# A change to a kernel

A Trainium2 kernel in raw Bass. Each change is traced through the code before it is run; then its result is given, and at the end why.

## The inputs

From the reference program:

~~~python
D_MODEL = 1024
BATCH = 1
SEQ = 512
DEPTH = 2
DEC_BATCH = 8
DEC_SEQ = 1
PAST_LEN = 2048
PAGE_SIZE = 128
MIX_HALF = D_MODEL // 2
SC_WIDTH = MIX_HALF
SC_K = 3
GLA_HEADS = 4
GLA_DV = MIX_HALF // GLA_HEADS
GLA_DK = GLA_DV // 2
GLA_RANK = 16
GLA_TAU = 16.0
GLA_CHUNK = 16
FOX_HEADS = 8
FOX_HD = MIX_HALF // FOX_HEADS
Q_BLOCK = 128
FOX_BIAS_LO = 3.0
FOX_BIAS_HI = 12.0
CF_WIDTH = MIX_HALF
CF_K = 31
D_FF = ((8 * D_MODEL + 3 * 256 - 1) // (3 * 256)) * 256
DN_ALPHA = (2 * DEPTH) ** 0.25
DN_BETA = (8 * DEPTH) ** -0.25
EPS = 1e-5
AB_SPLITS = (SC_WIDTH, SC_WIDTH, SC_WIDTH, GLA_HEADS * GLA_DK, GLA_HEADS * GLA_DK, GLA_HEADS * GLA_DV, GLA_HEADS * GLA_DV, GLA_RANK)
CD_SPLITS = (FOX_HEADS * FOX_HD, FOX_HEADS * FOX_HD, FOX_HEADS * FOX_HD, FOX_HEADS, CF_WIDTH, CF_WIDTH)
F32 = jnp.float32
kernel_name = 'hybrid_conv_gla_fox_conformer_step'
~~~

The reference program's inputs, by name, type and shape:

~~~text
x_prompt: float32 [1, 512, 1024]
x_sample: float32 [8, 1, 1024]
state_conv_a: float32 [8, 2, 512]
state_gla: float32 [8, 4, 64, 128]
cache_k: float32 [160, 128, 8, 64]
cache_v: float32 [160, 128, 8, 64]
cache_logf: float32 [160, 128, 8]
state_conv_d: float32 [8, 30, 512]
page_table: int32 [8, 16]
ab_w_in: float32 [1024, 3088]
ab_conv_w: float32 [3, 512]
gla_w_gate2: float32 [16, 256]
gla_b_gate: float32 [256]
gla_norm_g: float32 [128]
ab_w_out: float32 [1024, 1024]
cd_w_in: float32 [1024, 2568]
fox_b_f: float32 [8]
cf_conv_w: float32 [31, 512]
cf_conv_b: float32 [512]
cf_ln_g: float32 [512]
cf_ln_b: float32 [512]
cd_w_out: float32 [1024, 1024]
ffn_w_in: float32 [2, 1024, 5632]
ffn_w_out: float32 [2, 2816, 1024]
ln_g: float32 [2, 2, 1024]
ln_b: float32 [2, 2, 1024]
~~~

## The kernel

This version passes the check below. Parts that the changes do not touch are left out, as marked.

~~~python
from contextlib import ExitStack
import numpy as np
import concourse.bass as bass
from concourse import mybir
F32 = mybir.dt.float32
F32R = mybir.dt.float32r
BF16 = mybir.dt.bfloat16
I32 = mybir.dt.int32
ALU = mybir.AluOpType
ACT = mybir.ActivationFunctionType
AX = mybir.AxisListType.X
P = 128
D = 1024
KD = D // P
TP = 512
TS = 8
T = TP + TS
HT = T // 2
TX = T + 2
NB = 8
# ... lines 21 to 32 left out
GC = TP // P
LEVELS = 7
CF_TAPS = 31
D_SAMPLE_STEPS = 8
RAW = 4
SPLIT = 2
TILES_AB = 24
# ... lines 40 to 59 stand in the diff
    _n += _w
PARAM_COLS = _n
# ... lines 62 to 64 left out
def bass_hybrid_step(nc, A, O):
    with ExitStack() as ctx:
        base = (nc.sbuf_base + 31) // 32 * 32
        def at(name, shape, offset, dt=F32):
            return nc.alloc_sbuf_tensor_at(name, shape, dt, offset=base + offset)
        def sem(name):
            return ctx.enter_context(nc.semaphore(name))
        TB = T * 4
        x = at("x", [P, KD, T], 0)
        o_xs = KD * TB
        xh = at("xh", [P, KD, TX], o_xs, F32R)
        xl = at("xl", [P, KD, TX], o_xs + KD * TX * 4, F32R)
        o_w = o_xs + 2 * KD * TX * 4
        SLOT = HALF_KF * P
# ... lines 79 to 81 left out
        o_z = o_w + (RAW + 2 * SPLIT) * SLOT * 4
# ... lines 83 to 90 left out
        par = keep("par", [P, PARAM_COLS])
# ... lines 92 to 99 left out
        wgb = keep("wgb", [P, TILES_CD, 2])
# ... lines 101 to 105 left out
        small_a = keep("small_a", [P, 64])
        small_b = keep("small_b", [P, 64])
        small_c = keep("small_c", [P, 64])
        small_d = keep("small_d", [P, 64])
        tiny = keep("tiny", [P, 16])
        u_sample = keep("u_sample", [P, 4, TS])
        past = keep("past", [P, 4 * NB])
        self_p = keep("self_p", [P, 64])
        eps_c = keep("eps_c", [P, 1])
# ... lines 115 to 118 left out
        ident = con[:, 0:128]
        ones = con[:, 128:256]
# ... lines 121 to 135 left out
        pj = at("pj", [P, TILES_AB, T], o_z)
        mh_ab = at("mh_ab", [P, KD, T], o_z, F32R)
        ml_ab = at("ml_ab", [P, KD, T], o_z + 16 * TB, F32R)
        o_g = o_z + TILES_AB * TB
        attn = at("attn", [P, GC * 4, P], o_g)
        vtok = at("vtok", [P, GC, 512], o_g + 8192)
# ... lines 142 to 144 left out
        kwtok = at("kwtok", [P, GC, 256], o_xs)
        gla_s = at("gla_s", [P, GC, 2, P], o_xs + 4096)
        sam_q = at("sam_q", [P, NB, 2, 32], o_g + 28672)
# ... lines 148 to 161 stand in the diff
        U_PAD = CF_TAPS - 1
# ... lines 163 to 170 left out
        conv_hi = at("conv_hi", [P, 4, T], o_z + CD_A * TB, F32R)
        conv_lo = at("conv_lo", [P, 4, T], o_z + CD_GATE * TB, F32R)
        fox_hi = at("fox_hi", [P, 4, T], o_k, F32R)
        fox_lo = at("fox_lo", [P, 4, T], o_z + CD_Q * TB, F32R)
        lf_later = at("lf_later", [P, PAGES, 64], o_d)
        w_f = at("w_f", [P, 32 * KD + P], o_z + CD_K * TB)
        frow = [at(f"frow{i}", [P, T], o) for i, o in enumerate((o_gate_t, o_gate_t + TB, o_d + 8448, o_d + 8448 + TB,
                                                                 o_d + 8448 + 2 * TB))]
        left_rows = at("left_rows", [P, TP], o_gate_t, BF16)
        right_rows = [at("right_rows0", [P, TP], o_gate_t + TB, BF16), at("right_rows1", [P, TP], o_d + 8448 + TB, BF16)]
# ... lines 181 to 196 left out
        ps = ctx.enter_context(nc.psum_tensor("ps", [P, 8, 512], F32))
        x_in = [sem(f"x_in{i}") for i in range(5)]
        par_in = sem("par_in")
# ... lines 200 to 228 left out
        cd_scaled, cd_done = sem("cd_scaled"), sem("cd_done")
# ... lines 230 to 236 left out
        logf_sent = sem("logf_sent")
# ... lines 238 to 244 stand in the diff
        attn_zero = sem("attn_zero")
        kw_diff, kw_exp, kw_ready, kw_turned, kw_tok = (sem(n) for n in ("kw_diff", "kw_exp", "kw_ready", "kw_turned", "kw_tok"))
        kv_sum, state_c, o_sum, o_copied = (sem(n) for n in ("kv_sum", "state_c", "o_sum", "o_copied"))
        sam_decay, sam_decayed, vsam_turned, vsam_copied, vb_sum, vb_used, sam_state, sq_staged, sam_rows, sam_o = (
            sem(n) for n in ("sam_decay", "sam_decayed", "vsam_turned", "vsam_copied", "vb_sum", "vb_used", "sam_state", "sq_staged", "sam_rows", "sam_o"))
        rms_squared, token_sum, rms_std, root_ready, root_cast, g_silu, conv_y, y_ab = (
            sem(n) for n in ("rms_squared", "token_sum", "rms_std", "root_ready", "root_cast", "g_silu", "conv_y", "y_ab"))
# ... lines 252 to 263 left out
        s_ready_all, m_diag, m_cast, s_shifted, p_all, l_part, l_sum, pv_all = (
            sem(n) for n in ("s_ready_all", "m_diag", "m_cast", "s_shifted", "p_all", "l_part", "l_sum", "pv_all"))
        u_ready, d_tap, d_sampled, y_cd = (sem(n) for n in ("u_ready", "d_tap", "d_sampled", "y_cd"))
        m_part, m_rows, r_ready, past_copied, l_copied = (
            sem(n) for n in ("m_part", "m_rows", "r_ready", "past_copied", "l_copied"))
# ... lines 269 to 271 left out
        PH = {}
        s0 = t0 = 0
        for name, slots, tiles in (("ab_in", 24, 24), ("ab_out", 8, 16), ("f0_in", 44, 44), ("f0_out", 16, 8),
                                   ("cd_in", 20, 20), ("cd_out", 8, 16), ("f1_in", 44, 44), ("f1_out", 16, 8)):
# ... lines 276 to 279 left out
        def halves(ap):
            return ap.rearrange("p (h n) -> p h n", h=2)
        @block.sync
        def _(sp):
# ... lines 284 to 332 left out
            def page_slots(first, behind):
                for u in range(first, behind):
                    if u % 4 == 0:
                        of_batch[0] = page_ids(u // 4 % NB * PAGES)
                    cache = A["cache_kt"] if u < 4 * NB else A["cache_v"]
                    sp.wait_ge(pages_free, u + 1)
                    for g in range(4):
                        sp.dma_start(pages[:, u % 4, g, :], cache[bass.ds(of_batch[0][4 * (u % 4) + g], 1)].rearrange("o p n -> p (o n)"))\
                          .then_inc(page_in[u % 4], 16)
            of_batch, issued = [None], 0
            for m in range(TILES_CD - 8 + SPLIT):
                count = 2 if m < 4 else KEYS_BEHIND[m + 2]
# ... lines 345 to 354 stand in the diff
            with sp.Fori(0, 11) as i:
# ... lines 356 to 366 left out
        def _(act):
            own = [0]
            def link(ins):
                own[0] += 1
                ins.then_inc(act_own, 1)
                act.wait_ge(act_own, own[0])
# ... lines 373 to 535 left out
            for k in range(KD):
                if k < 2:
                    act.wait_ge(w_first_in[k], 16)
                    nc.scalar.activation(wh[:, 0, 512 * k:512 * k + 512], raw[:, 0, 512 * k:512 * k + 512], ACT.Copy)\
                        .then_inc(w_first_hi, 1)
                act.wait_ge(x_in[k if k < 2 else 1 + k // 2], 16)
                split_rows(xh, x[:, k, :], k)
# ... lines 543 to 550 stand in the diff
            act.wait_ge(setup, 2)
            def level_exps(levels):
                for l in levels:
                    act.wait_ge(lv_diff, l + 1)
                    nc.scalar.activation(gdiff[:, l % 2], gdiff[:, l % 2], ACT.Exp, scale=1.0 / 16.0).then_inc(lv_exp, 1)
            def linear_attention(i):
                if i == 0:
                    act.wait_ge(z_sum, 1)
                    for t in range(2):
                        last = nc.scalar.activation(halves(zpre[:, t, :]), ps[:, 4 + 2 * t:6 + 2 * t, 0:HT], ACT.Identity,
                                                    bias=par[:, PARAM_AT["b_gate"] + t:PARAM_AT["b_gate"] + t + 1])
# ... lines 562 to 611 left out
            def outputs_of(two):
                act.wait_ge(o_sum, two + 1)
                for c in (2 * two, 2 * two + 1):
                    at_ = 256 * (c % 2)
# ... lines 616 to 618 left out
                act.wait_ge(o_copied, two + 1)
                cols = slice(256 * two, 256 * two + 256)
# ... lines 621 to 627 stand in the diff
                    outputs_of(0)
# ... lines 629 to 635 stand in the diff
                    deviations_of(1)
# ... lines 637 to 649 left out
            def forget_gates():
# ... lines 651 to 654 left out
                nc.scalar.activation(frow[3][:], frow[2][:], ACT.Exp, scale=-1.0).then_inc(f_log, 1)
            def shifted(i, j, done, func=ACT.Identity):
                act.wait_ge(cd_scaled, done + 1)
# ... lines 658 to 666 stand in the diff
                nc.scalar.activation(score_rows[:], ps[:, 5 + 2 * part, :], ACT.Copy).then_inc(ks_copied, 1)
            def cached_exps(part):
                act.wait_ge(s_shifted, part + 1)
                nc.scalar.activation(s_all[:, 4 * part:4 * part + 4], s_all[:, 4 * part:4 * part + 4], ACT.Exp).then_inc(p_all, 1)
# ... lines 671 to 686 left out
            def at_slot(i, j):
                if (i, j) == (4, 3):
                    exps(0)
                if i == 0:
# ... lines 691 to 694 left out
                    else:
# ... lines 696 to 712 stand in the diff
# ... lines 713 to 747 left out
            def evacuate(pair):
                act.wait_ge(pv_done, 4 * pair + 4)
                nc.scalar.activation(pj2[:, CD_Q + pair, 0:TP], ps[:, 4, :], ACT.Copy).then_inc(o_evac, 1)
            for n in range(STEPS):
# ... lines 752 to 754 left out
# ... lines 755 to 761 stand in the diff
            evacuate(3)
            act.wait_ge(o_evac, 4)
            act.wait_ge(y_cd, 1)
# ... lines 765 to 918 left out
        def _(pe):
# ... lines 920 to 1080 left out
            def diagonal_scores(part):
                pe.wait_ge(lv_kept, LEVELS - 1 + part)
                for u in range(8):
                    h2, hp, c = u % 2, u // 2 % 2, 2 * part + u // 4
                    r0, place = 64 * h2, 2 * (c % 2) + hp
# ... lines 1086 to 1090 left out
            def linear_attention(i):
                if i == 0:
                    pe.wait_ge(r_copied, 1)
# ... lines 1094 to 1100 stand in the diff
                    pe.wait_ge(z_log, 1)
# ... lines 1102 to 1144 left out
            def attention_inside(i, j):
# ... lines 1146 to 1156 left out
                    diagonal_scores(0)
# ... lines 1158 to 1169 stand in the diff
                pe.wait_ge(kw_ready, 1)
# ... lines 1171 to 1176 left out
            def chunk_states():
                pe.wait_ge(kw_tok, 1)
                pe.wait_ge(v_tok, 1)
# ... lines 1180 to 1190 stand in the diff
                        for h2 in range(2):
                            h = 2 * hp + h2
                            mm = nc.tensor.matmul(ps[:, 4 + 2 * two + h2, at_:at_ + P], vtok[:, c, P * h:P * h + P],
                                                  attn[:, 8 * h2 + 2 * c + hp, :], start=True, stop=c == 0)
                        for h2 in range(2):
                            r0 = 64 * h2
# ... lines 1197 to 1200 left out
            def sums_of(two):
# ... lines 1202 to 1224 stand in the diff
                elif m == 1:
# ... lines 1226 to 1256 left out
            def turn_scores(part):
                pe.wait_ge(ks_copied, part + 1)
                pe.wait_ge(s_ready_all, part)
                for s in range(4):
                    mm = nc.tensor.transpose(ps[:, 6, P * s:P * s + P], score_rows[:, P * s:P * s + P], ident)
                mm.then_inc(kt_done, 1)
            def scores(n):
# ... lines 1264 to 1275 left out
                for h2 in range(2):
                    r0 = 64 * h2 + 32 * (pair % 2)
# ... lines 1278 to 1282 left out
            def key_slots(i, j):
# ... lines 1284 to 1290 stand in the diff
                    key_slot(u)
                first = sum(VALUES_BEHIND.get(t, 0) for t in range(m))
# ... lines 1293 to 1304 left out
                if i == 2 and j % 2 == 0:
# ... lines 1306 to 1319 stand in the diff
                if s == 0:
# ... lines 1321 to 1337 left out
            def maxima_turned(part, bank):
                pe.wait_ge(m_part, part + 1)
                nc.tensor.transpose(ps[0:32, bank, P:2 * P], small_a[:, 32 * part:32 * part + 32], ident).then_inc(m_rows, 1)
# ... lines 1341 to 1391 left out
            def value_sums(part):
                pe.wait_ge(v_masked, part + 1)
                for pair in range(4):
                    mm = nc.tensor.matmul(ps[:, 5 + 2 * part, 4 * pair:4 * pair + 4], v_rows[:, P * pair:P * pair + P],
                                          batch_of, start=True, stop=True)
                mm.then_inc(pv_all, 1)
# ... lines 1398 to 1422 left out
            for n in range(STEPS):
# ... lines 1424 to 1431 stand in the diff
                turned(n)
                for _ in range(STEP_VALUES[n]):
                    value_slot(used)
                    used += 1
# ... lines 1436 to 1444 stand in the diff
            product("f1_in", split=5 * KD, ln=3)
# ... lines 1446 to 1464 left out
        def _(dve):
            own = [0]
            V = nc.vector
            def link(ins):
                own[0] += 1
                ins.then_inc(dve_own, 1)
                dve.wait_ge(dve_own, own[0])
# ... lines 1472 to 1475 left out
            def copy_tile(name, dst, m, j):
                dve.wait_ge(slot_used, m + (SPLIT + PH[name][0] + 1))
                V.tensor_copy(dst[:, bass.ds(m, 1), :].rearrange("p o (h n) -> p (o h) n", h=2), acc(j))\
                    .then_inc(acc_free[j % 2], 1)
            def copy_tiles(name, dst, first, behind):
                with dve.Fori(first // 2, behind // 2) as i:
                    for j in range(2):
                        copy_tile(name, dst, i * 2 + j, j)
# ... lines 1484 to 1594 left out
            def normalise_last(idx):
# ... lines 1596 to 1606 left out
                dve.wait_ge(ln_std, LN_OF[idx] + 1)
# ... lines 1608 to 1614 stand in the diff
            def rest_rows(src, lo):
                for k in range(KD):
                    dve.wait_ge(x_hi, lo + k + 1)
                    V.tensor_tensor(xl[:, k, 0:T], src(k), xh[:, k, 0:T].bitcast(F32), ALU.subtract).then_inc(x_split, 1)
# ... lines 1619 to 1672 left out
            link(V.memset(q_wide[:], 0.0))
# ... lines 1674 to 1686 stand in the diff
            link(V.scalar_tensor_tensor(out=loga[:], in0=zpre[:], scalar=0.0, in1=zexp[:], op0=ALU.min, op1=ALU.subtract))
            dve.sem_inc(log_a, 1)
# ... lines 1689 to 1695 stand in the diff
# ... lines 1696 to 1732 left out
            copy_tile("ab_in", pj, 8, 0)
# ... lines 1734 to 1795 left out
                        copy_tile("ab_in", pj, 4 * i + j, j)
# ... lines 1797 to 1854 left out
            def gate_of(two):
                dve.wait_ge(rms_squared, 1 if two == 2 else two + 2)
                link(V.tensor_tensor(gla_o[:, :, tokens(two)], gla_o[:, :, tokens(two)], pj[:, AB_G:AB_G + 4, tokens(two)], ALU.mult))
            def sample_normed():
                dve.wait_ge(rms_std, 1)
                link(V.reciprocal(rms_sq[:, :, TP:T], rms_sq[:, :, TP:T]))
                V.scalar_tensor_tensor(out=gla_o[:, :, TP:T], in0=gla_o[:, :, TP:T], scalar=par_of("norm_g", 1),
# ... lines 1862 to 1870 stand in the diff
# ... lines 1871 to 1889 left out
            for h in range(4):
                dve.wait_ge(x_hi, KD + 5 + h)
                V.tensor_tensor(ml_ab[:, 4 + h, :], gla_o[:, h, :], mh_ab[:, 4 + h, :].bitcast(F32), ALU.subtract).then_inc(x_split, 1)
# ... lines 1893 to 1895 left out
# ... lines 1896 to 1903 stand in the diff
                return pj2[:, CD_GROUPS[m // 4] + m % 4, :]
            def taken(m):
                dve.wait_ge(slot_used, m + (SPLIT + PH["cd_in"][0] + 1))
                V.tensor_copy(wgb[:, m, :], ps[:, 2 * (m % 2) + 1, HT:HT + 2]).then_inc(wgb_ready, 1)
# ... lines 1908 to 1910 left out
                V.scalar_tensor_tensor(out=halves(tile_of(m)), in0=halves(mean[:]), scalar=wgb[:, m, 0:1], in1=acc(m),
                                       op0=ALU.mult, op1=ALU.subtract).then_inc(acc_free[m % 2], 1)
            def of_rows(m):
                dst = tile_of(m)
# ... lines 1915 to 1921 stand in the diff
# ... lines 1922 to 1986 left out
            def add_decay(part):
                dve.wait_ge(kt_done, part + 1)
                four = slice(4 * part, 4 * part + 4)
                V.tensor_tensor(s_all[:, four, :, 0:PAGES].rearrange("p b h g -> p (b h) g"),
                                ps[:, 6, :].rearrange("p (g c) -> p c g", c=32),
                                decay[:, four].rearrange("p b h g -> p (b h) g"), ALU.add).then_inc(s_ready_all, 1)
# ... lines 1993 to 2001 stand in the diff
                    link(last)
                    last = V.memset(upad_flat[:, (t + 1) * U_ROW:(t + 1) * U_ROW + U_PAD], 0.0)
                own[0] += 1
                last.then_inc(dve_own, 1)
                dve.wait_ge(dve_own, own[0])
# ... lines 2007 to 2016 stand in the diff
                    else:
                        dve.wait_ge(d_tap, tap_of[t])
                        ins = V.scalar_tensor_tensor(out=out, in0=upad[:, t, j:j + TP], scalar=wd[:, t, j:j + 1], in1=out,
                                                     op0=ALU.mult, op1=ALU.add)
                    ins.then_inc(d_tap, 1)
                    taps_issued[0] += 1
                    tapped[t], tap_of[t] = j + 1, taps_issued[0]
            sa = s_all[:].rearrange("p b h g -> p (b h) g")
            def maxima(part):
                dve.wait_ge(s_ready_all, part + 1)
                V.tensor_reduce(small_a[:, 32 * part:32 * part + 32], sa[:, 32 * part:32 * part + 32], AX, ALU.max).then_inc(m_part, 1)
            def maxima_diagonal(part, bank):
                dve.wait_ge(m_rows, part + 1)
                link(V.tensor_reduce(small_c[0:32, 0:1], ps[0:32, bank, P:2 * P], AX, ALU.max))
                V.tensor_scalar(small_b[0:32, 0:32], ident[0:32, 0:32], small_c[0:32, 0:1], None, ALU.mult).then_inc(m_diag, 1)
# ... lines 2032 to 2036 left out
            def stage_p(b):
                if b >= 2:
                    dve.wait_ge(pages_free, 4 * b + 32)
                    past_at = 8 * ((b - 2) % 4)
                    V.memset(p_blocks[:, b % 2, :, past_at:past_at + 8], 0.0)
                at_ = 8 * (b % 4)
                V.tensor_copy(p_blocks[:, b % 2, :, at_:at_ + 8],
                              s_all[:, b:b + 1, :, 0:PAGES].rearrange("p o h g -> p g (o h)")).then_inc(p_staged, 1)
# ... lines 2045 to 2054 left out
            def inverse_sum(n):
                b = n % 2 * 2
                dve.wait_ge(exp_done, n + 1)
                V.reciprocal(tiny[:, 8 + b:10 + b], tiny[:, 4 + b:6 + b]).then_inc(r_ready, 1)
            for i in range(1, 5):
                for j in range(4):
                    taken(4 * i + j)
                    of_rows(4 * i + j)
# ... lines 2063 to 2070 stand in the diff
                    if (i, j) == (1, 1):
                        dve.wait_ge(later_sum, 1)
                        V.tensor_copy(decay[:].rearrange("p b h g -> p g (b h)"),
                                      ps[:, 6:8, :].rearrange("p k (g n) -> p (k g) n", g=8)).then_inc(decay_ready, 1)
# ... lines 2075 to 2107 stand in the diff
                    dve.wait_ge(pv_all, part)
                V.tensor_tensor(v_rows[:].rearrange("p (h d) -> p h d", h=8),
                                ps[:, 5 + 2 * part, :].rearrange("p (h d) -> p h d", h=8),
                                pick[:, :, None].to_broadcast([P, 8, 64]), ALU.mult).then_inc(v_masked, 1)
            def keep_past(part):
                dve.wait_ge(pv_all, part + 1)
                V.tensor_copy(past[:, 16 * part:16 * part + 16].rearrange("p (b a) -> p b a", a=4),
                              ps[:, 5 + 2 * part, 0:16].rearrange("p (a b) -> p b a", a=4)).then_inc(past_copied, 1)
# ... lines 2116 to 2129 left out
                last.then_inc(cv_centered, 1)
# ... lines 2131 to 2145 stand in the diff
                elif n == 6:
                    cached_inverse()
                if n == 9:
                    keep_past(0)
# ... lines 2150 to 2156 stand in the diff
                taps(max(0, STEP_TAPS[n] - 3), 4)
# ... lines 2158 to 2177 stand in the diff
                V.tensor_tensor(fox_lo[:, k, :], pj2[:, CD_Q + k, :], fox_hi[:, k, :].bitcast(F32), ALU.subtract).then_inc(x_split, 1)
# ... lines 2179 to 2209 left out
def _chunks(a):
    return np.moveaxis(a.reshape((a.shape[0] // P, P) + a.shape[1:]), 0, 1)
def _slots(w, blocks):
    parts = w.shape[0] // (P * blocks)
    w = w.reshape(parts, blocks, P, w.shape[1] // P, P)
    return np.ascontiguousarray(w.transpose(3, 0, 2, 1, 4)).reshape(-1, P, blocks * P)
# ... lines 2216 to 2249 left out
def kernel(x_prompt, x_sample, state_conv_a, state_gla, cache_k, cache_v, cache_logf, state_conv_d, page_table,
# ... lines 2251 to 2256 left out
    def arr(a):
        return np.asarray(a)
    arrays = {}
# ... lines 2260 to 2263 left out
    arrays["w_ab_in"] = _slots(np.concatenate([v, q, k, cg, hv, bg, g], 1), KD)
# ... lines 2265 to 2271 stand in the diff
        arrays[f"w_f{l}_in"] = _slots(wi, KD)
        arrays[f"w_f{l}_out"] = _slots(arr(ffn_w_out)[l], HALF_KF)
    par = np.zeros((P, PARAM_COLS), np.float32)
    def put(name, a, rows=slice(0, P)):
        a = np.asarray(a)
        a = a.reshape(a.shape[0], -1)
        par[rows, PARAM_AT[name]:PARAM_AT[name] + a.shape[1]] = a
# ... lines 2279 to 2283 left out
    put("cf_lb", _chunks(arr(cf_ln_b)))
# ... lines 2285 to 2292 stand in the diff
    arrays["consts"], arrays["imask"] = _constants()
# ... lines 2294 to 2325 left out
~~~

## The check

Each version is built for the chip and then run in the instruction-level simulator with its race detector on. The run must end, and the outputs must be finite and agree with the reference within bounds. A version can fail by a data race, a semaphore race, a deadlock, NaN or inf, wrong values, a read of memory that it has not written, or a refusal by the build. The simulator fills memory that was never written with NaN and refuses most reads of bytes that still belong to an earlier tile.

## Change 1, to the kernel above

~~~diff
--- before.py
+++ after.py
@@ -40,20 +40,22 @@
 TILES_CD = 20
 AB_V, AB_Q, AB_K, AB_CG, AB_HV, AB_BG, AB_G = 0, 4, 6, 8, 12, 16, 20
 CD_Q, CD_K, CD_V, CD_GATE, CD_A = 0, 4, 8, 12, 16
-CD_GROUPS = (CD_Q, CD_GATE, CD_A, CD_K, CD_V)
+CD_GROUPS = (CD_Q, CD_GATE, CD_K, CD_GATE, CD_V)
+GATE_TILES = (4, 6, 12, 14)
+TILES_GATED = {1: (0, 1, 1, 2), 2: (2, 2, 2, 2), 3: (2, 3, 3, 4), 4: (4, 4, 4, 4)}
 STEPS = 16
-TAPS_BESIDE = {(1, 2): 5, (1, 3): 3, (2, 0): 7, (2, 1): 5, (2, 2): 7, (2, 3): 5, (3, 0): 2, (3, 1): 4, (3, 2): 1, (3, 3): 6, (4, 0): 6, (4, 1): 7, (4, 2): 3, (4, 3): 3}
+TAPS_BESIDE = {(1, 2): 5, (1, 3): 3, (2, 0): 7, (2, 1): 7, (2, 2): 7, (2, 3): 7, (3, 0): 3, (3, 1): 1, (3, 2): 1, (3, 3): 3, (4, 0): 6, (4, 1): 7, (4, 2): 4, (4, 3): 3}
 STEP_TAPS = (5, 5, 5, 4, 5, 5, 4, 5, 4, 5, 4, 5, 4, 0, 0, 0)
 CONV_AT = 13
 UNIT_TILES = (3, 0, 2, 1)
-KEYS_BEHIND = {5: 4, 6: 2, 7: 2, 8: 3, 9: 2, 10: 2, 11: 3, 12: 2, 13: 2, 14: 3, 15: 2, 16: 2, 17: 3}
-VALUES_BEHIND = {18: 2, 19: 3}
+KEYS_BEHIND = {5: 4, 6: 2, 7: 3, 8: 2, 9: 3, 10: 2, 11: 3, 12: 2, 13: 3, 14: 2, 15: 3, 16: 3}
+VALUES_BEHIND = {17: 2, 18: 3, 19: 3}
 VALUES_AHEAD = 2
-STEP_VALUES = (1, 2, 1, 3, 1, 2, 1, 3, 1, 2, 1, 3, 1, 2, 1, 0)
-QUERY_BESIDE = {7: 2, 8: 3, 10: 4, 12: 5, 13: 6, 15: 7}
-STAGED_IN = {0: 2, 2: 3, 4: 4, 6: 5, 8: 6, 10: 7}
+STEP_VALUES = (1, 2, 1, 3, 1, 2, 1, 3, 1, 2, 1, 3, 1, 0, 0, 0)
+QUERY_BESIDE = {6: 2, 8: 3, 10: 4, 11: 5, 13: 6, 14: 7}
+STAGED_IN = {0: 3, 2: 4, 4: 5, 6: 6, 8: 7}
 _PARAMS = [("ln_gb", 64), ("conv_a", 12), ("conv_d", 124), ("cf_b", 4), ("cf_g", 4), ("cf_lb", 4),
-           ("b_gate", 2), ("norm_g", 1), ("b_f", 1), ("w_r", 128), ("w_gate2", 256)]
+           ("b_gate", 2), ("norm_g", 1), ("b_f", 1), ("w_r", 256), ("w_gate2", 256)]
 PARAM_AT, _n = {}, 0
 for _name, _w in _PARAMS:
     PARAM_AT[_name] = _n
@@ -148,14 +150,13 @@
         sam_copy = at("sam_copy", [P, 512], o_g + 30720)
         gla_kv = at("gla_kv", [P, NB, 2, P], o_z + AB_V * TB)
         rms_sq = at("rms_sq", [P, 4, T], o_z + AB_Q * TB)
+        roots = at("roots", [P, 2, 256], o_g + 16384)
         gdiff = at("gdiff", [P, 2, 2, TP], o_g + 16384)
         zpre = at("zpre", [P, 2, T], o_g)
         zexp = at("zexp", [P, 2, T], o_g + 16384)
-        r_t = at("r_t", [16, T], o_g + 24576)
+        r_t = at("r_t", [P, T], o_g + 24576)
         gcum = at("gcum", [P, 2, TP], o_g + 24576)
         loga = at("loga", [P, 2, T], o_g + 28672)
-        wr_hi = at("wr_hi", [P, 240], o_z + (AB_G + 3) * TB, F32R)
-        wr_lo = at("wr_lo", [P, 240], o_z + (AB_G + 3) * TB + 960, F32R)
         qk = [at("qk0", [P, 2, TP], o_lf_pages), at("qk1", [P, 2, TP], o_gate_t)]
         vsam = at("vsam", [NB, 512], o_rstd)
         pj2 = at("pj2", [P, TILES_CD, T], o_z)
@@ -238,7 +239,7 @@
         conv_sent = sem("conv_sent")
         table_clamped = sem("table_clamped")
         w_first_in = [sem(f"w_first_in{h}") for h in range(2)]
-        w_first_hi, w_first_lo, wr_rounded, wr_rest = (sem(n) for n in ("w_first_hi", "w_first_lo", "wr_rounded", "wr_rest"))
+        w_first_hi, w_first_lo = (sem(n) for n in ("w_first_hi", "w_first_lo"))
         r_sum, r_copied, z_sum, z_log, log_a = (sem(n) for n in ("r_sum", "r_copied", "z_sum", "z_log", "log_a"))
         v_turned, v_tok = sem("v_turned"), sem("v_tok")
         lv_diff, lv_exp, lv_qk, lv_scores, lv_kept = (sem(n) for n in ("lv_diff", "lv_exp", "lv_qk", "lv_scores", "lv_kept"))
@@ -345,10 +346,11 @@
                 page_slots(issued, issued + count)
                 issued += count
                 weight_slot("cd_in" if m < TILES_CD - 8 else "cd_out", 2 + m // 4 if m < TILES_CD - 8 else 0, m % 4)
-            page_slots(issued, 4 * NB + 9)
+            beside = 4 * NB + 4 + sum(VALUES_BEHIND.values())
+            page_slots(issued, beside)
             sp.wait_ge(slot_used, SPLIT + PH["cd_in"][0] + TILES_CD)
             sp.dma_start(conv_state[:], A["conv_d_state"]).then_inc(state_in, 16)
-            page_slots(4 * NB + 9, 8 * NB)
+            page_slots(beside, 8 * NB)
             for j in range(SPLIT, RAW):
                 weight_slot("cd_out", 0, j)
             weights("cd_out", 1)
@@ -543,8 +545,6 @@
             act.wait_ge(w_landed[1], 16)
             nc.scalar.activation(wh[:, 1, 0:KD * P], raw[:, 1, 0:KD * P], ACT.Copy).then_inc(w_first_hi, 1)
             act.wait_ge(par_in, 16)
-            a = PARAM_AT["w_r"]
-            nc.scalar.activation(wr_hi[:], par[:, a:a + 240], ACT.Copy).then_inc(wr_rounded, 1)
             act.wait_ge(con_in, 16)
             nc.scalar.activation(ident_b[:], ident, ACT.Copy)
             nc.scalar.activation(causal_b[:], con[:, 904:1032], ACT.Copy).then_inc(setup, 1)
@@ -621,7 +621,7 @@
                 nc.scalar.activation(rms_sq[:, :, cols], gla_o[:, :, cols], ACT.Square).then_inc(rms_squared, 1)
             def deviations_of(two):
                 act.wait_ge(token_sum, two + 1)
-                nc.scalar.activation(small_c[:, 8 * two:8 * two + 8], ps[:, 4 + 2 * two, 0:8], ACT.Sqrt, bias=eps_c[:, 0:1], scale=1.0 / P)\
+                nc.scalar.activation(roots[:, two, :], ps[:, 4 + 2 * two, 0:256], ACT.Sqrt, bias=eps_c[:, 0:1], scale=1.0 / P)\
                     .then_inc(rms_std, 1)
             def heads_beside(j):
                 if j == 0:
@@ -629,7 +629,7 @@
                 elif j == 1:
                     outputs_of(1)
                     act.wait_ge(token_sum, 1)
-                    nc.scalar.activation(rms_sq[:, :, TP:T], ps[:, 4, 32:32 + 4 * TS].rearrange("p (h b) -> p h b", h=4),
+                    nc.scalar.activation(rms_sq[:, :, TP:T], ps[:, 4, 256:256 + 4 * TS].rearrange("p (h b) -> p h b", h=4),
                                          ACT.Sqrt, bias=eps_c[:, 0:1], scale=1.0 / P).then_inc(rms_std, 1)
                     deviations_of(0)
                 elif j == 2:
@@ -658,9 +658,9 @@
                 dst = pj2[:, CD_GROUPS[i] + j, :]
                 nc.scalar.activation(dst, dst, func, bias=wgb[:, 4 * i + j, 1:2]).then_inc(cd_done, 1)
             def gate_shifted(t):
-                act.wait_ge(cd_scaled, 4 + t + 1)
+                act.wait_ge(cd_scaled, 4 + 4 * (t // 2) + t + 1)
                 dst = pj2[:, CD_GATE + t, :]
-                nc.scalar.activation(dst, dst, ACT.Sigmoid, bias=wgb[:, 4 + 2 * t, 1:2]).then_inc(cd_done, 1)
+                nc.scalar.activation(dst, dst, ACT.Sigmoid, bias=wgb[:, GATE_TILES[t], 1:2]).then_inc(cd_done, 1)
             def score_rows_of(part):
                 act.wait_ge(pages_free, 16 * part + 20)
                 act.wait_ge(kt_done, part)
@@ -696,17 +696,17 @@
                         for t in range(4):
                             shifted(0, t, t)
                     return
-                if (i, j) == (4, 2):
+                if (i, j) == (4, 1):
                     score_rows_of(1)
-                if i in (1, 2) and j % 2 == 0:
-                    gate_shifted(2 * i - 2 + j // 2)
-                elif i == 3:
-                    shifted(3, j, 8 + j)
+                if i in (1, 3) and j % 2 == 0:
+                    gate_shifted(i - 1 + j // 2)
+                elif i == 2:
+                    shifted(2, j, 6 + j)
                 elif i == 4:
                     shifted(4, j, 12 + j)
                 if (i, j) == (2, 3):
                     score_rows_of(0)
-                if (i, j) == (4, 1):
+                if (i, j) == (4, 0):
                     cached_exps(0)
                 if i == 1:
                     scaled_row(1, 2 * j)
@@ -755,7 +755,7 @@
                 if n < STEPS - 1:
                     exps(n + 1)
                     probabilities(n + 1)
-                if n == 3:
+                if n == 1:
                     cached_exps(1)
                 if n in (CONV_AT + 1, CONV_AT + 2):
                     conv_squares(n - CONV_AT - 1)
@@ -1094,7 +1094,7 @@
                     for t in range(2):
                         for h in range(2):
                             a = PARAM_AT["w_gate2"] + P * t
-                            mm = nc.tensor.matmul(ps[:, 4 + 2 * t + h, 0:HT], par[0:16, a:a + P], r_t[:, HT * h:HT * h + HT],
+                            mm = nc.tensor.matmul(ps[:, 4 + 2 * t + h, 0:HT], par[:, a:a + P], r_t[:, HT * h:HT * h + HT],
                                                   start=True, stop=True)
                     mm.then_inc(z_sum, 1)
                 elif i == 1:
@@ -1158,12 +1158,14 @@
                 elif (i, j) == (5, 3):
                     diagonal_scores(1)
             def gate_rows():
-                pe.wait_ge(wr_rest, 1)
-                for k in range(KD):
-                    for w, rows, a, z in ((wr_hi, xh, True, False), (wr_hi, xl, False, False), (wr_lo, xh, False, True)):
-                        for h in range(2):
-                            mm = nc.tensor.matmul(ps[:, 4 + h, 0:HT], w[:, 16 * k:16 * k + P], rows[:, k, HT * h:HT * h + HT],
-                                                  start=k == 0 and a, stop=k == KD - 1 and z)
+                pe.wait_ge(par_in, 16)
+                for h in range(2):
+                    for two in range(2):
+                        for g in range(4):
+                            k = 4 * two + g
+                            a = PARAM_AT["w_r"] + 32 * k
+                            mm = nc.tensor.matmul(ps[32 * g:32 * g + 32, 4 + h, 0:HT], par[:, a:a + 32], x[:, k, HT * h:HT * h + HT],
+                                                  start=two == 0, stop=two == 1)
                 mm.then_inc(r_sum, 1)
             product("ab_in", split=0, behind_slot=gate_rows, behind_body=linear_attention, inside=attention_inside)
             def keys_turned():
@@ -1180,11 +1182,13 @@
                 pe.wait_ge(lv_kept, LEVELS + 2)
                 for c in range(GC):
                     for hp in range(2):
-                        mm = nc.tensor.matmul(ps[:, 4 + c, 256 * hp:256 * hp + 256], kwtok[:, c, P * hp:P * hp + P],
-                                              vtok[:, c, 256 * hp:256 * hp + 256], start=True, stop=True)
+                        for h2 in range(2):
+                            r0, at_ = 64 * h2, 256 * hp + P * h2
+                            mm = nc.tensor.matmul(ps[r0:r0 + 64, 4 + c, at_:at_ + P], kwtok[:, c, P * hp + r0:P * hp + r0 + 64],
+                                                  vtok[:, c, at_:at_ + P], start=True, stop=True)
                     mm.then_inc(kv_sum, 1)
             def outputs_of(two):
-                pe.wait_ge(state_c, GC)
+                pe.wait_ge(state_c, 2 * two + 2)
                 for c in (2 * two, 2 * two + 1):
                     for hp in range(2):
                         at_ = 256 * (c % 2) + P * hp
@@ -1202,23 +1206,21 @@
                 pe.wait_ge(o_copied, two + 1)
                 pe.wait_ge(rms_squared, two + 2)
                 if two == 0:
-                    nc.tensor.matmul(ps[:, 4, 32:32 + 4 * TS].rearrange("p (h b) -> p h b", h=4), ones, rms_sq[:, :, TP:T],
+                    nc.tensor.matmul(ps[:, 4, 256:256 + 4 * TS].rearrange("p (h b) -> p h b", h=4), ones, rms_sq[:, :, TP:T],
                                      start=True, stop=True)
-                for c in range(2):
-                    for h in range(4):
-                        t = P * (2 * two + c)
-                        mm = nc.tensor.matmul(ps[:, 4 + 2 * two, 4 * c + h:4 * c + h + 1], rms_sq[:, h, t:t + P], ones[:, 0:1],
-                                              start=True, stop=True)
+                for h in range(4):
+                    mm = nc.tensor.matmul(ps[32 * h:32 * h + 32, 4 + 2 * two, 0:256], ones[:, 0:32],
+                                          rms_sq[:, h, 256 * two:256 * two + 256], start=True, stop=True)
                 mm.then_inc(token_sum, 1)
             def roots_cast(two):
                 pe.wait_ge(root_ready, two + 1)
-                for c in range(2):
-                    for h in range(4):
-                        at_ = 8 * two + 4 * c + h
-                        place = 256 * (h % 2) + P * c
-                        mm = nc.tensor.matmul(ps[:, 4 + 2 * two + h // 2, place:place + P], small_c[:, at_:at_ + 1].to_broadcast([P, P]), ident,
-                                              start=True, stop=True)
-                mm.then_inc(root_cast, 1)
+                for odd in range(2):
+                    if odd:
+                        pe.wait_ge(root_cast, 2 * two + 1)
+                    for h in (odd, odd + 2):
+                        mm = nc.tensor.matmul(ps[:, 4 + 2 * two + h // 2, 256 * odd:256 * odd + 256], ones[32 * h:32 * h + 1, :],
+                                              roots[32 * h:32 * h + 1, two, :], start=True, stop=True)
+                    mm.then_inc(root_cast, 1)
             def heads_behind(m):
                 if m == 0:
                     keys_turned()
@@ -1284,7 +1286,7 @@
                 m = 4 * i + j
                 if m == 5:
                     pe.wait_ge(ln_std, 2)
-                elif m == 16:
+                elif m == 15:
                     self_scores()
                 first = sum(KEYS_BEHIND.get(t, 0) for t in range(m))
                 for u in range(first, first + KEYS_BEHIND.get(m, 0)):
@@ -1306,14 +1308,15 @@
                     forget_logits(j // 2)
                 elif i == 2:
                     forget_parts_added(j // 2)
-                if m == 17:
+                if m == 16:
                     maxima_cast(0, 4)
                 elif m == 18:
+                    turn_scores(1)
                     scores(0)
                 elif m == 19:
-                    turn_scores(1)
+                    maxima_turned(1, 6)
             def within_tile(i, j):
-                if (i, j) == (4, 1):
+                if (i, j) == (4, 0):
                     maxima_turned(0, 4)
             def key_slot(u):
                 b, s = u // 4, u % 4
@@ -1424,8 +1427,6 @@
                 if n < STEPS - 1:
                     scores(n + 1)
                 if n == 0:
-                    maxima_turned(1, 6)
-                elif n == 1:
                     maxima_cast(1, 6)
                 elif n == 5:
                     cached_sums()
@@ -1436,9 +1437,10 @@
                 outputs(n)
                 if n == 8:
                     value_sums(0)
+                if n == 13:
+                    value_sums(1)
                 if n in (CONV_AT, CONV_AT + 1):
                     conv_mean(n - CONV_AT)
-            value_sums(1)
             conv_variance(0)
             conv_variance(1)
             product_halves("cd_out", 4 * KD, cd_rows, 0)
@@ -1608,7 +1610,7 @@
                 V.reciprocal(small_c[:, 8:13], small_c[:, 0:5]).then_inc(root_ready, 1)
                 for k in range(5, KD):
                     center(k)
-                dve.wait_ge(root_cast, 3)
+                dve.wait_ge(root_cast, 5)
                 for k in range(KD):
                     dve.wait_ge(ln_middle, k + 1)
                     V.tensor_tensor(halves(x[:, k, :]), halves(x[:, k, :]), ps[:, 2:4, 0:HT], ALU.mult).then_inc(ln_scaled, 1)
@@ -1674,13 +1676,11 @@
             link(V.memset(qblk[:], 0.0))
             link(V.memset(small_b[:], 0.0))
             rest_rows(x_rows, 0)
-            dve.wait_ge(wr_rounded, 1)
-            a = PARAM_AT["w_r"]
-            V.tensor_tensor(wr_lo[:], par[:, a:a + 240], wr_hi[:].bitcast(F32), ALU.subtract).then_inc(wr_rest, 1)
             copy_tiles("ab_in", pj, 0, 2)
             dve.wait_ge(r_sum, 1)
-            V.tensor_copy(halves(r_t[:]), ps[0:16, 4:6, 0:HT]).then_inc(r_copied, 1)
+            V.tensor_copy(halves(r_t[:]), ps[:, 4:6, 0:HT]).then_inc(r_copied, 1)
             copy_tiles("ab_in", pj, 2, 4)
+            copy_tile("ab_in", pj, 4, 0)
             dve.wait_ge(par_in, 16)
             dve.wait_ge(con_in, 16)
             dve.wait_ge(z_log, 1)
@@ -1689,7 +1689,8 @@
             for t in range(2):
                 last = V.tensor_tensor_scan(gcum[:, t, :], scan_on, loga[:, t, 0:TP], 0.0, ALU.mult, ALU.add)
             link(last)
-            copy_tiles("ab_in", pj, 4, 8)
+            copy_tile("ab_in", pj, 5, 1)
+            copy_tiles("ab_in", pj, 6, 8)
             dve.wait_ge(acc_free[0], 4 + 1)
             dve.wait_ge(acc_free[1], 4 + 1)
             link(V.tensor_scalar(pj[:, AB_Q:AB_Q + 2, :], pj[:, AB_Q:AB_Q + 2, :], 64 ** -0.5, None, ALU.mult))
@@ -1862,9 +1863,9 @@
                                        in1=rms_sq[:, :, TP:T], op0=ALU.mult, op1=ALU.mult).then_inc(y_ab, 1)
             def roots_of(two):
                 dve.wait_ge(rms_std, two + 2)
-                V.reciprocal(small_c[:, 8 * two:8 * two + 8], small_c[:, 8 * two:8 * two + 8]).then_inc(root_ready, 1)
+                V.reciprocal(roots[:, two, :], roots[:, two, :]).then_inc(root_ready, 1)
             def normed(two):
-                dve.wait_ge(root_cast, two + 1)
+                dve.wait_ge(root_cast, 2 * two + 2)
                 rows = gla_o[:, :, tokens(two)]
                 V.scalar_tensor_tensor(out=rows, in0=rows, scalar=par_of("norm_g", 1),
                                        in1=ps[:, 4 + 2 * two:6 + 2 * two, :].rearrange("p k (h t) -> p (k h) t", h=2),
@@ -1896,8 +1897,8 @@
             residual("f0_out", 1)
             CD0 = PH["cd_in"][2] // 2
             def tile_of(m):
-                if m // 4 in (1, 2):
-                    t = (m - 4) // 2
+                if m // 4 in (1, 3):
+                    t = GATE_TILES.index(m - m % 2)
                     if m % 2:
                         return upad_flat[:, t * U_ROW + U_PAD:t * U_ROW + U_PAD + T]
                     return pj2[:, CD_GATE + t, :]
@@ -1915,7 +1916,7 @@
                 dve.wait_ge(acc_free[m % 2], m // 2 + (CD0 + 2))
                 ins = V.scalar_tensor_tensor(out=dst, in0=dst, scalar=-(64 ** -0.5) if m < 4 else -1.0, in1=rstd[:],
                                              op0=ALU.mult, op1=ALU.mult)
-                if m // 4 in (1, 2) and m % 2:
+                if m // 4 in (1, 3) and m % 2:
                     link(ins)
                 else:
                     ins.then_inc(cd_scaled, 1)
@@ -1993,9 +1994,10 @@
             wd = par_of("conv_d", 4 * CF_TAPS).rearrange("p (t j) -> p t j", j=CF_TAPS)
             tapped, tap_of, taps_issued = [0] * 4, [0] * 4, [0]
             def gated_tile(t):
-                dst = tile_of(5 + 2 * t)
-                dve.wait_ge(cd_done, 4 + t + 1)
-                link(V.scalar_tensor_tensor(out=dst, in0=dst, scalar=wgb[:, 5 + 2 * t, 1:2], in1=pj2[:, CD_GATE + t, :],
+                m = GATE_TILES[t] + 1
+                dst = tile_of(m)
+                dve.wait_ge(cd_done, 4 + 4 * (t // 2) + t + 1)
+                link(V.scalar_tensor_tensor(out=dst, in0=dst, scalar=wgb[:, m, 1:2], in1=pj2[:, CD_GATE + t, :],
                                             op0=ALU.add, op1=ALU.mult))
                 last = V.tensor_copy(u_sample[:, t, :], dst[:, TP:T])
                 if t < 3:
@@ -2007,10 +2009,11 @@
                 dve.sem_inc(u_ready, 1)
             def taps(count, tiles):
                 for _ in range(count):
-                    t = min(range(tiles), key=lambda t: (tapped[t], t))
+                    left = [t for t in range(tiles) if tapped[t] < CF_TAPS]
+                    if not left:
+                        return
+                    t = min(left, key=lambda t: (tap_of[t], t))
                     j = tapped[t]
-                    if j == CF_TAPS:
-                        return
                     out = pj2[:, CD_GATE + t, 0:TP]
                     if j == 0:
                         ins = V.tensor_scalar(out, upad[:, t, 0:TP], wd[:, t, 0:1], par_of("cf_b", 4)[:, t:t + 1], ALU.mult, ALU.add)
@@ -2063,8 +2066,8 @@
                     weight_rest(4 * i + j)
                     if (i, j) == (1, 0):
                         V.memset(upad_flat[:, 0:U_PAD], 0.0)
-                    if i in (1, 2) and j % 2 == 1:
-                        gated_tile(2 * i - 2 + j // 2)
+                    if i in (1, 3) and j % 2 == 1:
+                        gated_tile(i - 1 + j // 2)
                     if i == 1:
                         scale_row(1, 2 * j)
                         scale_row(1, 2 * j + 1)
@@ -2075,33 +2078,37 @@
                         dve.wait_ge(decay_ready, 1)
                         V.memset(s_all[:, :, :, PAGES], NEG)
                         link(V.memset(p_blocks[:], 0.0))
-                    if (i, j) == (3, 3):
+                    if (i, j) == (3, 2):
                         add_decay(0)
                     if 4 * i + j in QUERY_BESIDE:
                         stage_query(QUERY_BESIDE[4 * i + j])
                     if i == 3 and j < 3:
                         forget_gates(j)
-                    if (i, j) == (4, 0):
+                    if (i, j) == (3, 3):
                         dve.wait_ge(self_sum, 1)
                         link(V.tensor_copy(s_all[0:1, :, :, PAGES].rearrange("p b (a c) -> p b a c", a=4),
                                            ps[0:1, 4, 0:64].rearrange("p (a b c) -> p b a c", a=4, b=NB)))
                         maxima(0)
-                    elif (i, j) == (4, 1):
+                    elif (i, j) == (4, 0):
                         shift(0, 4)
-                        taps(TAPS_BESIDE[4, 1] // 2, 4)
+                        taps(TAPS_BESIDE[4, 0] // 2, 4)
                         dve.wait_ge(p_all, 1)
                         for b in range(2):
                             stage_p(b)
-                    done = TAPS_BESIDE[4, 1] // 2 if (i, j) == (4, 1) else 0
-                    taps(TAPS_BESIDE.get((i, j), 0) - done, min((4 * i + j - 3) // 2, 4))
-                    if (i, j) == (4, 0):
+                    done = TAPS_BESIDE[4, 0] // 2 if (i, j) == (4, 0) else 0
+                    taps(TAPS_BESIDE.get((i, j), 0) - done, TILES_GATED[i][j])
+                    if (i, j) == (3, 3):
                         maxima_diagonal(0, 4)
-                    if (i, j) == (3, 3):
-                        dve.wait_ge(cd_done, 12)
+                    if (i, j) == (3, 0):
+                        dve.wait_ge(cd_done, 10)
                         V.tensor_tensor(small_a[:].rearrange("p (a b c) -> p a b c", a=4, b=NB), qblk[:],
                                         pj2[:, CD_K:CD_K + 4, TP:T][:, :, :, None].to_broadcast([P, 4, NB, 2]), ALU.mult).then_inc(self_in, 1)
                     if (i, j) == (4, 2):
                         unit_max(0)
+                    elif (i, j) == (4, 3):
+                        stage_p(2)
+                        add_decay(1)
+                        maxima(1)
             def mask_values(part):
                 dve.wait_ge(pages_free, 52 + 16 * part)
                 if part > 0:
@@ -2131,15 +2138,26 @@
             def conv_variance(h):
                 dve.wait_ge(cv_var, h + 1)
                 V.tensor_scalar(rstd[:, cols(h)], ps[:, 6 - h, 0:HT], 1.0 / 512, None, ALU.mult).then_inc(cv_taken, 1)
+            def sample_outputs():
+                keep_past(1)
+                dve.wait_ge(past_copied, 2)
+                dve.wait_ge(l_copied, 1)
+                for h2 in range(2):
+                    r = slice(64 * h2, 64 * h2 + 64)
+                    def of(ap):
+                        return ap.rearrange("p (b a c) -> p a b c", b=NB, a=4)[:, :, :, h2]
+                    cached = past[r, :].rearrange("p (b a) -> p a b", a=4)
+                    acc_o = small_a[r, 0:32].rearrange("p (a b) -> p a b", a=4)
+                    link(V.tensor_tensor(acc_o, of(self_p[r, :]), pj2[r, CD_V:CD_V + 4, TP:T], ALU.mult))
+                    link(V.tensor_tensor(acc_o, acc_o, cached, ALU.add))
+                    last = V.tensor_tensor(pj2[r, CD_Q:CD_Q + 4, TP:T], acc_o, of(small_d[r, :]), ALU.mult)
+                last.then_inc(y_cd, 1)
             inverse_sum(0)
-            add_decay(1)
-            maxima(1)
+            maxima_diagonal(1, 6)
             for n in range(STEPS):
                 if n < STEPS - 1:
                     unit_max(n + 1)
                 if n == 0:
-                    maxima_diagonal(1, 6)
-                elif n == 1:
                     shift(1, 6)
                 elif n == 4:
                     cached_parts()
@@ -2150,7 +2168,13 @@
                 if n == 8:
                     mask_values(0)
                 if n in STAGED_IN:
+                    if STAGED_IN[n] == 4:
+                        dve.wait_ge(p_all, 2)
                     stage_p(STAGED_IN[n])
+                if n == 13:
+                    mask_values(1)
+                elif n == 14:
+                    sample_outputs()
                 taps(min(3, STEP_TAPS[n]), 4)
                 if n < STEPS - 1:
                     inverse_sum(n + 1)
@@ -2158,20 +2182,6 @@
                 if n in (CONV_AT + 1, CONV_AT + 2):
                     conv_center(n - CONV_AT - 1)
             assert tapped == [CF_TAPS] * 4
-            mask_values(1)
-            keep_past(1)
-            dve.wait_ge(past_copied, 2)
-            dve.wait_ge(l_copied, 1)
-            for h2 in range(2):
-                r = slice(64 * h2, 64 * h2 + 64)
-                def of(ap):
-                    return ap.rearrange("p (b a c) -> p a b c", b=NB, a=4)[:, :, :, h2]
-                cached = past[r, :].rearrange("p (b a) -> p a b", a=4)
-                acc_o = small_a[r, 0:32].rearrange("p (a b) -> p a b", a=4)
-                link(V.tensor_tensor(acc_o, of(self_p[r, :]), pj2[r, CD_V:CD_V + 4, TP:T], ALU.mult))
-                link(V.tensor_tensor(acc_o, acc_o, cached, ALU.add))
-                last = V.tensor_tensor(pj2[r, CD_Q:CD_Q + 4, TP:T], acc_o, of(small_d[r, :]), ALU.mult)
-            last.then_inc(y_cd, 1)
             dve.wait_ge(o_evac, 4)
             for k in range(4):
                 dve.wait_ge(x_hi, 4 * KD + 1 + k)
@@ -2265,7 +2275,7 @@
     arrays["w_ab_out"] = _half_slots(arr(ab_w_out), 0)
     cq, ck, cv, cf, ca, cgate = np.split(arr(cd_w_in), np.cumsum([512, 512, 512, 8, 512]), axis=1)
     by_tile = np.stack([cgate.reshape(D, 4, P), ca.reshape(D, 4, P)], 2).reshape(D, 2 * 4 * P)
-    arrays["w_cd_in"] = _slots(np.concatenate([cq, by_tile, ck, cv], 1), KD)
+    arrays["w_cd_in"] = _slots(np.concatenate([cq, by_tile[:, 0:512], ck, by_tile[:, 512:1024], cv], 1), KD)
     arrays["w_cd_out"] = _half_slots(arr(cd_w_out), 0)
     for l in range(2):
         wi = arr(ffn_w_in)[l].reshape(D, 2, KF, P).transpose(0, 2, 1, 3).reshape(D, 2 * DFF)
@@ -2285,8 +2295,9 @@
     put("b_gate", _chunks(arr(gla_b_gate)))
     put("norm_g", arr(gla_norm_g)[:, None])
     put("b_f", arr(fox_b_f)[_row_heads()][:, None])
-    put("w_gate2", arr(gla_w_gate2), slice(0, 16))
-    put("w_r", _chunks(r))
+    for g in range(4):
+        put("w_gate2", arr(gla_w_gate2), slice(32 * g, 32 * g + 16))
+    put("w_r", np.pad(_chunks(r), ((0, 0), (0, 0), (0, 16))))
     eights = np.arange(P)[:, None] % 32 == _row_heads()[None, :]
     arrays["w_f"] = np.concatenate([np.pad(_chunks(cf), ((0, 0), (0, 0), (0, 24))).reshape(P, -1), eights.astype(np.float32)], 1)
     arrays["params"] = par
~~~

### Trace

1. The hunks in order:
   - Constants: `CD_GROUPS` becomes (Q, GATE, K, GATE, V), `GATE_TILES` is new, the schedules are rewritten, and `w_r` grows to 256 columns.
   - Tiles: `roots` [P,2,256] is added at `o_g + 16384`, `r_t` takes all 128 partitions, and `wr_hi`/`wr_lo` go with their semaphores.
   - sync: the page count before `conv_state` comes from `VALUES_BEHIND`.
   - ACT: `roots` replaces `small_c`, sample sums move to bank 4 columns 256:288, and cd waits and slots are renumbered.
   - PE: `gate_rows` is in four column groups, `z` has K=128, `chunk_states` is per head, `state_c` waits `2 * two + 2`, and `sums_of`/`roots_cast` are rewritten. The scores schedule shifts.
   - DVE: `root_cast` counts, tile 4 copied earlier, gate tiles in groups 1 and 3, sample outputs moved into step 14.
   - Host: packing of `w_cd_in`, `w_gate2` and `w_r`.

2. Schedule totals. `KEYS_BEHIND`: 4+2+3+2+3+2+3+2+3+2+3+3 = 32 = 4*NB. Values: 2 ahead + 8 behind + 22 in `STEP_VALUES` = 32. Taps: 64 beside + 60 in steps = 124 = 4*31, so `assert tapped == [CF_TAPS] * 4` can hold. All three agree.

3. `gate_rows`. Group g takes k = g and g+4 into `ps[32 * g:32 * g + 32, 4 + h, 0:HT]`; start and stop are per quadrant, so one group's start cannot clear another's bits: the Trainium skill makes the cleared region bank × written quadrant. HT = 260 fits a bank. The four partial sums land on partitions 32g..32g+15, and the padding columns give zeros on the rest. `w_gate2` is repeated at rows 32g..32g+15 and is zero elsewhere, so K=128 adds the parts. All of `r_t` is written by `V.tensor_copy(halves(r_t[:]), ps[:, 4:6, 0:HT])` before `r_copied`. `par` is covered by `pe.wait_ge(par_in, 16)`. `x` was already the source of the split rows; the product's own waits are left out.

4. DVE order in ab_in. Tile 4 (j=0) is now copied before `z_log`, tile 5 (j=1) after, then 6..7. `acc_free` still gets 4 per parity from tiles 0..7. Can tile 4 block `z_log`? It waits only for slot 4, and `z_sum` needs `r_copied`, which precedes it. No cycle shows.

5. `chunk_states` writes only the diagonal 64-row blocks; the reader is left out. `outputs_of(0)` writes banks 4 and 5, which held chunks 0 and 1, and waits `state_c` 2; `outputs_of(1)` writes 6 and 7 and waits 4. This fits one increment per chunk, as the old total GC indicates.

6. `sums_of` and `roots_cast`. Head h fills rows 32h..32h+31, columns 0:256 of bank 4+2*two; the sample sums sit at 256:288 and do not overlap. In `roots_cast`, heads 0 and 2 go to banks 4+2*two and 5+2*two; heads 1 and 3 use other row tiles of the same banks. Could two row tiles meet in one bank? `pe.wait_ge(root_cast, 2 * two + 1)` separates them, and matmuls complete in order. The counts become 2 and 4 for `normed`, and 5 for the last norm. The layout 256*(h%2) in bank h//2 matches `"p k (h t) -> p (k h) t"`. `roots` lies in the former `gdiff` bytes, whose level work `chunk_states` waited out; other aliases there are left out.

7. cd counters. `cd_scaled` rises 4 for Q, to 6 for gates 0 and 1, to 10 for K, to 12 for gates 2 and 3, to 16 for V. `gate_shifted` waits 5, 6, 11, 12; `shifted(2, j, 6 + j)` waits 7..10; V waits 13..16. `self_in` waits `cd_done` 10 after K. The weights are packed as cq, gate0,a0,gate1,a1, ck, gate2,a2,gate3,a3, cv. This matches `GATE_TILES`.

8. What occupied the K bytes before? `w_f = at("w_f", [P, 32 * KD + P], o_z + CD_K * TB)` is unchanged: 384*4 = 1536 bytes, inside the 2080 bytes of `pj2[:, CD_K]`. Previously K was group i = 3, first written at m = 12. Now `CD_GROUPS[2]` is `CD_K`, so m = 8 writes `pj2[:, CD_K + 0, :]`.

9. When does PE need `w_f`? In `key_slots`, `if i == 2 and j % 2 == 0:` runs `forget_logits(j // 2)`, at m = 8 and m = 10, and `elif i == 2:` runs `forget_parts_added` at m = 9 and 11. The bodies are left out; by shape and name `w_f` holds 8 blocks of 32 forget weights and the 128-column `eights` matrix, just what those two steps need. No diff line moves these calls or `w_f`. The old placement was safe because m = 12 came after all four calls.

10. Order at m = 8 now. DVE `taken(8)` waits `slot_used` for tile 8, then `V.scalar_tensor_tensor(out=halves(tile_of(m)), ...)` writes K tile 0; `of_rows(8)` and ACT's `shifted(2, 0, 6)` rewrite it. PE, in the same slot, reads `w_f` for `forget_logits(0)`. Does a wait hold DVE until PE has read it? The printed DVE lines for tile 8 wait on `slot_used`, then `acc_free`; neither is raised by the forget matmuls. The engines run independently, so nothing printed orders the read and the write.

11. At m = 10 it is worse: the accumulator of tile 8 must be released before that slot, and the release rides on the write of K. `forget_logits(1)` then reads K values as weights. Wrong forget gates would follow, but the unordered access at m = 8 comes first.

12. Remaining places: `sample_outputs` in step 14 keeps its `pv_all`, `past_copied` and `l_copied` waits, and PE issues `value_sums(1)` at n = 13 after `mask_values(1)`. No cycle appears among these printed lines.

13. Weighing: the certain overlap is `w_f` under K tile 0, whose write moved from m = 12 to m = 8 while its readers stay at m = 8..11. The forecast is a data race in SBUF between PE reads of `w_f` and DVE writes of the K tile, with wrong values behind it. The doubt left is that the forget bodies are unseen.

Verdict before the run: it fails with a data race (chance of passing: 10 in 100).

### Result

The version read memory that it had not written, or went out of bounds.

~~~text
RuntimeError: Attempt to read data for sbuf tensor w_f_117 (id: 74) accessed memory that's potentially conflicting with
  - pj2_108 (line 71, 
~~~

## Trying a fix

Steps 8 to 10 already found this fault: `w_f_117` (id 74) is the tensor being read, and `pj2_108`, placed at line 71 inside `at`, is the conflicting tensor; the message is cut after "line 71,". The forget weights need bytes that no tile writes before m = 12, and the V group, first written at m = 16, offers them.

~~~diff
--- before.py
+++ after.py
@@ -175,5 +175,5 @@
         fox_lo = at("fox_lo", [P, 4, T], o_z + CD_Q * TB, F32R)
         lf_later = at("lf_later", [P, PAGES, 64], o_d)
-        w_f = at("w_f", [P, 32 * KD + P], o_z + CD_K * TB)
+        w_f = at("w_f", [P, 32 * KD + P], o_z + CD_V * TB)
         frow = [at(f"frow{i}", [P, T], o) for i, o in enumerate((o_gate_t, o_gate_t + TB, o_d + 8448, o_d + 8448 + TB,
                                                                  o_d + 8448 + 2 * TB))]
~~~

The 1536 bytes fit in the first V tile of 2080. The forget matmuls stand at m = 8 to 11, and DVE writes V only after waiting for the slot of m = 16, which PE issues later, so the overlap closes. The risk is a left-out alias of the V bytes, or a load of `w_f` that waits only for the old bytes. Later schedule shifts are also untested by the first run. A pass is more likely than not. Chance of passing: 68 in 100.

The patched version passed the check.

The run confirms that `w_f` fits beside its neighbours in the V bytes; the patched version was not run on a chip. The patch cures the fault: the weights leave the bytes of K tile 0, and no wait is added. It gives up no part of the change, and the printed code shows no other place to mend. That the left-out load of `w_f` is ordered rests on the check, not on printed lines.

## Why change 1 failed

The rule is that values placed on the same bytes must not overlap in time: the last read of one has to come before the write of the next.

Before the change the order of the groups protected `w_f`. K was group 3, and DVE wrote its first tile only after waiting on `slot_used` of tile 12, which PE raises after the forget calls.

A chip would be harmed too: the code lets K values replace the weights before the forget matmuls read them. That is not run.

The trace in hindsight. Steps 8 to 11 reached the cause; step 13 gave it the wrong kind: "The forecast is a data race in SBUF between PE reads of `w_f` and DVE writes of the K tile".

Step 10 found no wait that orders the write after the read at m = 8, and step 13 let that possible race stand for the first report. Step 11 already had the stronger fact: the accumulator of tile 8 is released by the very instruction that writes K, `.then_inc(acc_free[m % 2], 1)`, and the slot of tile 10 needs that release. If PE meets that wait before the call, as step 11 takes it (the lines are left out), `forget_logits(1)` comes after the overwrite on every schedule. The check says that the simulator refuses such a read. Step 11 called it only "Wrong forget gates" and never tested it against that rule.

The sums in steps 2, 7 and 8 recount correctly.

To carry over. When a reorder of output groups writes a region earlier, list every tensor placed at that region's offset and compare the last read of the values it holds there with the new first write. Where the write is ordered before the read, expect the simulator, which refuses most such reads, to refuse the read as another tensor's bytes.
